# Layer-norm normalisation shared between ScalarE and VectorE, memory-value weights split by contraction half, and weight splits moved earlier around the rotation and preparation steps

A Trainium2 kernel in raw Bass, reviewed for correctness before it was run.

## The reference

~~~python
import math
import jax, jax.numpy as jnp
from jax import lax
import numpy as np
D_MODEL = 1024
BATCH = 1
SEQ = 256
DEPTH = 2
MEM_LEN = 256
XA_HEADS = 4
XA_HEAD_DIM = D_MODEL // XA_HEADS
D_FF = 256 * ((8 * D_MODEL // 3 + 255) // 256)
BRANCH_W = D_MODEL // 2
S5_GROUP = 16
S5_GROUPS = BRANCH_W // S5_GROUP
S5_STATE = 64
LRU_HEADS = 8
LRU_HEAD_DIM = BRANCH_W // LRU_HEADS
LRU_CONV = 4
LRU_C = 8.0
RW_HEAD_DIM = 64
RW_HEADS = BRANCH_W // RW_HEAD_DIM
RW_DECAY_RANK = 64
RW_A_RANK = 64
RW_GATE_RANK = 128
RW_COLS = 3 * BRANCH_W + RW_DECAY_RANK + RW_A_RANK + RW_GATE_RANK
N_BRANCH = 3
IN_COLS = BRANCH_W + 2 * BRANCH_W + RW_COLS + N_BRANCH * D_MODEL
IN_SPLITS = [BRANCH_W, 2 * BRANCH_W, 3 * BRANCH_W, 3 * BRANCH_W + RW_COLS]
RW_SPLITS = [BRANCH_W, 2 * BRANCH_W, 3 * BRANCH_W, 3 * BRANCH_W + RW_DECAY_RANK,
             3 * BRANCH_W + RW_DECAY_RANK + RW_A_RANK]
ALPHA = (2 * DEPTH) ** 0.25
BETA = (8 * DEPTH) ** -0.25
LN_EPS = 1e-5
RW_GN_EPS = 64e-5
kernel_name = "hybrid_s5_rglru_rwkv7_deepnorm_trunk"
F32 = jnp.float32
def layer_norm(x, g, b):
    xf = x.astype(F32)
    mu = jnp.mean(xf, -1, keepdims=True)
    var = jnp.mean(jnp.square(xf - mu), -1, keepdims=True)
    return ((xf - mu) * lax.rsqrt(var + LN_EPS) * g + b).astype(x.dtype)
def swiglu(x, wg, wu, wd):
    return (jax.nn.silu(x @ wg) * (x @ wu)) @ wd
def _lin_op(e1, e2):
    a1, b1 = e1
    a2, b2 = e2
    return a1 * a2, a2 * b1 + b2
def token_shift(z):
    return jnp.pad(z, ((0, 0), (1, 0), (0, 0)))[:, :-1]
def s5_branch(u, lam_re, lam_im, log_dt, b_re, b_im, c_re, c_im, d, glu_w1, glu_w2):
    bsz, seq, _ = u.shape
    uf = u.astype(F32).reshape(bsz, seq, S5_GROUPS, S5_GROUP)
    lam = lax.complex(lam_re.astype(F32), lam_im.astype(F32))
    dt = jnp.exp(log_dt.astype(F32))[:, None]
    lam_bar = jnp.exp(lam * dt)
    b_mat = lax.complex(b_re.astype(F32), b_im.astype(F32))
    c_mat = lax.complex(c_re.astype(F32), c_im.astype(F32))
    b_bar = ((lam_bar - 1.0) / lam)[..., None] * b_mat
    bu = jnp.einsum('bsgc,gpc->bsgp', uf.astype(jnp.complex64), b_bar)
    a_el = jnp.broadcast_to(lam_bar, (1, seq, S5_GROUPS, S5_STATE))
    _, states = lax.associative_scan(_lin_op, (a_el, bu), axis=1)
    y = jnp.real(jnp.einsum('bsgp,gcp->bsgc', states, c_mat))
    y = y + d.astype(F32).reshape(S5_GROUPS, S5_GROUP) * uf
    y = jax.nn.gelu(y.reshape(bsz, seq, BRANCH_W)).astype(u.dtype)
    return (y @ glu_w1) * jax.nn.sigmoid(y @ glu_w2)
def causal_depthwise_conv(x, w, b):
    ch = x.shape[-1]
    out = lax.conv_general_dilated(
        x, w[:, None, :].astype(x.dtype), window_strides=(1,), padding=[(LRU_CONV - 1, 0)],
        dimension_numbers=('NWC', 'WIO', 'NWC'), feature_group_count=ch)
    return out + b
def rglru_branch(zx, zy, conv_w, conv_b, wa, ba, wx, bx, lam, w_out):
    bsz, seq, _ = zx.shape
    xc = causal_depthwise_conv(zx, conv_w, conv_b)
    xh = xc.reshape(bsz, seq, LRU_HEADS, LRU_HEAD_DIM)
    gate_r = jax.nn.sigmoid((jnp.einsum('bshi,hij->bshj', xh, wa).reshape(bsz, seq, BRANCH_W) + ba).astype(F32))
    gate_i = jax.nn.sigmoid((jnp.einsum('bshi,hij->bshj', xh, wx).reshape(bsz, seq, BRANCH_W) + bx).astype(F32))
    log_a = -LRU_C * gate_r * jax.nn.softplus(-lam.astype(F32))
    a = jnp.exp(log_a)
    mult = jnp.sqrt(-jnp.expm1(2.0 * log_a))
    b_in = mult * gate_i * xc.astype(F32)
    _, h = lax.associative_scan(_lin_op, (a, b_in), axis=1)
    y = (h * jax.nn.gelu(zy.astype(F32))).astype(zx.dtype)
    return y @ w_out
def rwkv7_scan(r, w, k, v, a, b):
    bsz, _, h, n = r.shape
    def step(state, inp):
        r_t, w_t, k_t, v_t, a_t, b_t = inp
        sa = jnp.einsum('bhvk,bhk->bhv', state, a_t)
        state = (state * w_t[:, :, None, :] + sa[..., None] * b_t[:, :, None, :]
                 + v_t[..., None] * k_t[:, :, None, :])
        return state, jnp.einsum('bhvk,bhk->bhv', state, r_t)
    xs = tuple(jnp.moveaxis(t, 1, 0) for t in (r, w, k, v, a, b))
    _, ys = lax.scan(step, jnp.zeros((bsz, h, n, n), F32), xs)
    return jnp.moveaxis(ys, 0, 1)
def rwkv7_branch(z, mu, w0, w_up, a0, a_up, g_up, k_k, k_a, r_k, ln_g, ln_b, w_out):
    bsz, seq, _ = z.shape
    z = z + mu * (token_shift(z) - z)
    r, k, v, wd, ad, gd = jnp.split(z, RW_SPLITS, axis=-1)
    w_log = -jax.nn.softplus(-(w0 + jnp.tanh(wd) @ w_up).astype(F32)) - 0.5
    decay = jnp.exp(-jnp.exp(w_log))
    a = jax.nn.sigmoid((a0 + ad @ a_up).astype(F32))
    g = jax.nn.sigmoid(gd) @ g_up
    def heads(t):
        return t.astype(F32).reshape(bsz, seq, RW_HEADS, RW_HEAD_DIM)
    kk = heads(k * k_k)
    kk = kk * lax.rsqrt(jnp.sum(kk * kk, -1, keepdims=True) + 1e-12)
    k = k.astype(F32) * (1.0 + (a - 1.0) * k_a)
    rh, kh, vh, ah, wh = heads(r), heads(k), heads(v), heads(a), heads(decay)
    y = rwkv7_scan(rh, wh, kh, vh, -kk, kk * ah)
    y_mu = jnp.mean(y, -1, keepdims=True)
    y_var = jnp.mean(jnp.square(y - y_mu), -1, keepdims=True)
    y = ((y - y_mu) * lax.rsqrt(y_var + RW_GN_EPS)).reshape(bsz, seq, BRANCH_W) * ln_g + ln_b
    bonus = jnp.sum(rh * kh * r_k, -1, keepdims=True) * vh
    y = (y + bonus.reshape(bsz, seq, BRANCH_W)) * g
    return y.astype(z.dtype) @ w_out
def cross_attention(x, mem, wq, wkv, wo):
    bsz, seq, _ = x.shape
    q = (x @ wq).reshape(bsz, seq, XA_HEADS, XA_HEAD_DIM)
    k, v = jnp.split(mem @ wkv, 2, axis=-1)
    k = k.reshape(bsz, -1, XA_HEADS, XA_HEAD_DIM)
    v = v.reshape(bsz, -1, XA_HEADS, XA_HEAD_DIM)
    s = jnp.einsum('bshd,bmhd->bhsm', q, k).astype(F32) * (XA_HEAD_DIM ** -0.5)
    p = jax.nn.softmax(s, axis=-1).astype(x.dtype)
    o = jnp.einsum('bhsm,bmhd->bshd', p, v).reshape(bsz, seq, D_MODEL)
    return o @ wo
def setup_inputs(seed: int = 0) -> dict:
    key = jax.random.key(seed)
    ks = iter(jax.random.split(key, 64))
    L, D, F, W = DEPTH, D_MODEL, D_FF, BRANCH_W
    G, P, C = S5_GROUPS, S5_STATE, S5_GROUP
    def nrm(shape, scale):
        return jax.random.normal(next(ks), shape, F32) * scale
    def unif(shape, lo, hi):
        return jax.random.uniform(next(ks), shape, F32, lo, hi)
    def gain(shape):
        return 1.0 + nrm(shape, 0.02)
    lru_s = unif((L, W), 0.9, 0.999) ** (1.0 / LRU_C)
    inp = {}
    inp['x'] = nrm((BATCH, SEQ, D), 1.0)
    inp['mem'] = nrm((BATCH, MEM_LEN, D), 1.0)
    inp['ffn1_wg'] = nrm((L, D, F), D ** -0.5)
    inp['ffn1_wu'] = nrm((L, D, F), D ** -0.5)
    inp['ffn1_wd'] = nrm((L, F, D), BETA * F ** -0.5)
    inp['ln1_g'] = gain((L, D))
    inp['ln1_b'] = nrm((L, D), 0.01)
    inp['w_in'] = nrm((L, D, IN_COLS), D ** -0.5)
    inp['s5_lam_re'] = -0.5 + nrm((L, G, P), 0.01)
    inp['s5_lam_im'] = math.pi * jnp.arange(P, dtype=F32) + nrm((L, G, P), 0.01)
    inp['s5_log_dt'] = unif((L, G), math.log(1e-3), math.log(1e-1))
    inp['s5_b_re'] = nrm((L, G, P, C), (2 * C) ** -0.5)
    inp['s5_b_im'] = nrm((L, G, P, C), (2 * C) ** -0.5)
    inp['s5_c_re'] = nrm((L, G, C, P), (2 * P) ** -0.5)
    inp['s5_c_im'] = nrm((L, G, C, P), (2 * P) ** -0.5)
    inp['s5_d'] = nrm((L, W), 1.0)
    inp['s5_glu_w1'] = nrm((L, W, D), W ** -0.5)
    inp['s5_glu_w2'] = nrm((L, W, D), W ** -0.5)
    inp['lru_conv_w'] = nrm((L, LRU_CONV, W), LRU_CONV ** -0.5)
    inp['lru_conv_b'] = nrm((L, W), 0.01)
    inp['lru_wa'] = nrm((L, LRU_HEADS, LRU_HEAD_DIM, LRU_HEAD_DIM), LRU_HEAD_DIM ** -0.5)
    inp['lru_ba'] = nrm((L, W), 0.01)
    inp['lru_wx'] = nrm((L, LRU_HEADS, LRU_HEAD_DIM, LRU_HEAD_DIM), LRU_HEAD_DIM ** -0.5)
    inp['lru_bx'] = nrm((L, W), 0.01)
    inp['lru_lambda'] = jnp.log(lru_s) - jnp.log1p(-lru_s)
    inp['lru_w_out'] = nrm((L, W, D), W ** -0.5)
    inp['rw_mu'] = unif((L, RW_COLS), 0.0, 1.0)
    inp['rw_w0'] = jnp.linspace(-6.0, -1.0, W, dtype=F32) + nrm((L, W), 0.1)
    inp['rw_w_up'] = nrm((L, RW_DECAY_RANK, W), 0.1 * RW_DECAY_RANK ** -0.5)
    inp['rw_a0'] = nrm((L, W), 0.1)
    inp['rw_a_up'] = nrm((L, RW_A_RANK, W), 0.1 * RW_A_RANK ** -0.5)
    inp['rw_g_up'] = nrm((L, RW_GATE_RANK, W), RW_GATE_RANK ** -0.5)
    inp['rw_k_k'] = 0.85 + nrm((L, W), 0.02)
    inp['rw_k_a'] = gain((L, W))
    inp['rw_r_k'] = nrm((L, RW_HEADS, RW_HEAD_DIM), 0.1)
    inp['rw_ln_g'] = gain((L, W))
    inp['rw_ln_b'] = nrm((L, W), 0.01)
    inp['rw_w_out'] = nrm((L, W, D), W ** -0.5)
    inp['mix_w_out'] = nrm((L, D, D), BETA * D ** -0.5)
    inp['ln2_g'] = gain((L, D))
    inp['ln2_b'] = nrm((L, D), 0.01)
    inp['xa_wq'] = nrm((L, D, D), D ** -0.5)
    inp['xa_wkv'] = nrm((L, D, 2 * D), D ** -0.5)
    inp['xa_wo'] = nrm((L, D, D), BETA * D ** -0.5)
    inp['ln3_g'] = gain((L, D))
    inp['ln3_b'] = nrm((L, D), 0.01)
    inp['ffn2_wg'] = nrm((L, D, F), D ** -0.5)
    inp['ffn2_wu'] = nrm((L, D, F), D ** -0.5)
    inp['ffn2_wd'] = nrm((L, F, D), BETA * F ** -0.5)
    inp['ln4_g'] = gain((L, D))
    inp['ln4_b'] = nrm((L, D), 0.01)
    return inp
def reference(x, mem, ffn1_wg, ffn1_wu, ffn1_wd, ln1_g, ln1_b, w_in,
              s5_lam_re, s5_lam_im, s5_log_dt, s5_b_re, s5_b_im, s5_c_re, s5_c_im, s5_d,
              s5_glu_w1, s5_glu_w2,
              lru_conv_w, lru_conv_b, lru_wa, lru_ba, lru_wx, lru_bx, lru_lambda, lru_w_out,
              rw_mu, rw_w0, rw_w_up, rw_a0, rw_a_up, rw_g_up, rw_k_k, rw_k_a, rw_r_k,
              rw_ln_g, rw_ln_b, rw_w_out,
              mix_w_out, ln2_g, ln2_b,
              xa_wq, xa_wkv, xa_wo, ln3_g, ln3_b,
              ffn2_wg, ffn2_wu, ffn2_wd, ln4_g, ln4_b):
    bsz, seq, _ = x.shape
    for l in range(DEPTH):
        x = layer_norm(ALPHA * x + 0.5 * swiglu(x, ffn1_wg[l], ffn1_wu[l], ffn1_wd[l]), ln1_g[l], ln1_b[l])
        z = x @ w_in[l]
        z_s5, z_lx, z_ly, z_rw, z_gate = jnp.split(z, IN_SPLITS, axis=-1)
        y_s5 = s5_branch(z_s5, s5_lam_re[l], s5_lam_im[l], s5_log_dt[l], s5_b_re[l], s5_b_im[l],
                         s5_c_re[l], s5_c_im[l], s5_d[l], s5_glu_w1[l], s5_glu_w2[l])
        y_lru = rglru_branch(z_lx, z_ly, lru_conv_w[l], lru_conv_b[l], lru_wa[l], lru_ba[l],
                             lru_wx[l], lru_bx[l], lru_lambda[l], lru_w_out[l])
        y_rw = rwkv7_branch(z_rw, rw_mu[l], rw_w0[l], rw_w_up[l], rw_a0[l], rw_a_up[l], rw_g_up[l],
                            rw_k_k[l], rw_k_a[l], rw_r_k[l], rw_ln_g[l], rw_ln_b[l], rw_w_out[l])
        gates = jax.nn.sigmoid(z_gate.reshape(bsz, seq, N_BRANCH, D_MODEL))
        merged = gates[:, :, 0] * y_s5 + gates[:, :, 1] * y_lru + gates[:, :, 2] * y_rw
        x = layer_norm(ALPHA * x + merged @ mix_w_out[l], ln2_g[l], ln2_b[l])
        x = layer_norm(ALPHA * x + cross_attention(x, mem, xa_wq[l], xa_wkv[l], xa_wo[l]), ln3_g[l], ln3_b[l])
        x = layer_norm(ALPHA * x + 0.5 * swiglu(x, ffn2_wg[l], ffn2_wu[l], ffn2_wd[l]), ln4_g[l], ln4_b[l])
    return x
_drawn_inputs = setup_inputs
def setup_inputs(seed=0):
    import zlib
    import numpy as np
    out = dict(_drawn_inputs(seed))
    spreads = {}
    factors = {'ln1_b': 3.478,
     's5_lam_re': 64.0,
     's5_lam_im': 64.0,
     's5_log_dt': 64.0,
     's5_b_re': 64.0,
     's5_b_im': 64.0,
     's5_c_re': 64.0,
     's5_c_im': 64.0,
     'lru_conv_b': 8.0,
     'lru_ba': 200.0,
     'lru_bx': 64.0,
     'rw_w_up': 8.0,
     'rw_a0': 8.0,
     'rw_a_up': 8.0,
     'rw_k_k': 130.291,
     'rw_k_a': 8.0,
     'rw_ln_g': 8.0,
     'rw_ln_b': 35.707,
     'ln2_b': 3.469,
     'ln3_b': 3.683,
     'ln4_b': 3.533}
    for name, (base, spread) in spreads.items():
        noise = np.random.default_rng([zlib.crc32(name.encode()), seed]).standard_normal(out[name].shape)
        drawn = base * np.exp(spread * noise) if base else spread * noise
        out[name] = __import__('jax').numpy.asarray(drawn.astype(out[name].dtype))
    for name, factor in factors.items():
        out[name] = (out[name] * factor).astype(out[name].dtype)
    return out
~~~

## The kernel before

This version passed the check below.

Parts that the change does not touch are left out, as marked.

~~~python
from contextlib import ExitStack
import concourse.bass as bass
import numpy as np
from concourse import mybir
ALU = mybir.AluOpType
ACT = mybir.ActivationFunctionType
AX = mybir.AxisListType
F32 = mybir.dt.float32
F32R = mybir.dt.float32r
P = 128
D = 1024
T = 256
M = 256
L = 2
F = 2816
W = 512
NF = F // P
ND = D // P
NW = W // P
NT = T // P
NS = 16
C = 64
NC = T // C
NQ = NW * NC
XH = 4
RW0 = 3 * W
RWT = 14
GATE0 = RW0 + RWT * P
ALPHA = (2 * L) ** 0.25
LN_EPS = 1e-5
GN_EPS = 64e-5
RAW = 3
SPLIT = 2
PIECE = 1024
EDEC = float(np.exp(-0.5))
MAGIC = 1.5 * 2.0 ** 23
TWO_PI = 2.0 * np.pi
PI_A = 6.28125
PI_B = float(np.float32(TWO_PI - PI_A).view(np.uint32) & np.uint32(0xFFFFF000)) and float(
    np.array([np.float32(TWO_PI - PI_A).view(np.uint32) & np.uint32(0xFFFFF000)], np.uint32).view(np.float32)[0])
PI_C = float(TWO_PI - PI_A - PI_B)
ROWS_A = [("lam_re", NS), ("lam_im", NS), ("log_dt", NS), ("s5_d", NW), ("conv_w", 4 * NW), ("conv_b", NW),
          ("ba", NW), ("bx", NW), ("lam", NW), ("mu", RWT), ("w0", NW), ("a0", NW), ("k_k", NW), ("k_a", NW),
          ("r_k", NW), ("gn_g", NW), ("gn_b", NW)]
ROWS_B = [(f"ln{n}_{x}", ND) for n in range(4) for x in "gb"]
CONST = [("ident", P), ("heads", P), ("maskG", P), ("strict", C)] + \
        [(f"off{b}", C) for b in (1, 2, 4, 8, 16, 32)] + \
        [("eye2", C), ("time", T), ("reset", T), ("half_state", 2), ("half_chan", 2), ("cols", 8)]
def columns(rows, start=0):
    at, where = start, {}
    for name, n in rows:
# ... lines 52 to 54 left out
CCOL, NCONST = columns(CONST)
PCOL_A, NA = columns(ROWS_A)
PCOL_B, NB = columns(ROWS_B, P)
# ... lines 58 to 97 left out
BANKS_OF = {"rowsT": 1, "memT": 4, "bcT": 4, "lnT": 4, "g0": 1, "u0": 1, "g1": 1, "u1": 1, "z": 1, "gate": 1, "w1": 2, "w2": 2,
            "lru": 2, "rw": 2, "k": 1, "v": 1, "q": 1, "attn": 1}
NOT_WEIGHTS = ("attn", "rowsT", "bcT", "memT", "lnT")
PLAN = plan()
FFN_KINDS = "gud"
PIECES = [(kind, j, m) for kind, j in PLAN if kind not in NOT_WEIGHTS for m in range(2)]
INDEX = {x: n for n, x in enumerate(PIECES)}
PLAIN = ("w1", "w2", "lru", "rw")
SPLIT_AT = {}
LO_AT = {}
# ... lines 108 to 112 left out
SPLITS = list(SPLIT_AT)
ROTA = [(x, b) for x in PLAN for b in range(BANKS_OF.get(x[0], 0))]
ROTA_AT = {x: n for n, x in enumerate(ROTA)}
ZORD = [x[1] for x in PLAN if x[0] == "z"]
def trunk(nc, io, consts, out):
    with ExitStack() as ctx:
# ... lines 119 to 128 left out
        def sem(name):
            s = nc.alloc_semaphore(name)
# ... lines 131 to 166 left out
        HALF_PI, TINY, GNE, NEG_HALF, LNE, ONE, ZERO = (ccol(k) for k in range(7))
# ... lines 168 to 176 left out
        BK = view(reg_a, 4096, NW, NC, 2, C)
# ... lines 178 to 182 left out
        G = view(reg_r, 0, NQ * 2, P)
        BKtok = view(reg_r, 4096, NQ, P)
        SV = view(reg_r, 6144, NC, 8, C)
# ... lines 186 to 190 left out
        V_AT = 1024 + 8 * (T + 1)
        LX_AT = 1024 + RWT * (T + 1)
# ... lines 193 to 205 left out
        AR = view(work, 0, NW, NC, 2, C)
# ... lines 207 to 217 left out
        bt_tmp = [view(work, 11776 + 256 * i, NS, 16) for i in range(2)]
        xf = view(work, 6144, ND, T)
        qT = view(work, 4096, ND, T)
        merged_r = [rounded("merged_hi", w_at, 7168, ND, T), rounded("merged_lo", w_at, 9216, ND, T)]
        s5m = view(work, 0, 2, 2, T)
        s5v = view(work, 1024, 2, T)
# ... lines 224 to 227 left out
        col = {}
        at = [0]
        def small_cols(name, n):
            col[name] = small[:, at[0]:at[0] + n]
            at[0] += n
            return col[name]
        stats = [small_cols(f"stats{t}", 12) for t in range(NT)]
        mv = [small_cols(f"mv{t}", 2) for t in range(NT)]
        vare = [small_cols(f"vare{t}", 1) for t in range(NT)]
        rstd = [small_cols(f"rstd{t}", 1) for t in range(NT)]
        dt_, xr, rho, th, em, den = (small_cols(n, NS) for n in ("dt", "xr", "rho", "th", "em", "den"))
        ang, rnd, phi, s1, c1, aab = (small_cols(n, NS) for n in ("ang", "rnd", "phi", "s1", "c1", "aab"))
        nre, nim, fr, fi, t1, t2 = (small_cols(n, NS) for n in ("nre", "nim", "fr", "fi", "t1", "t2"))
        dt_raw = small_cols("dt_raw", 2)
        u_, w_, w2_, pl = (small_cols(n, NW) for n in ("u", "w", "w2", "pl"))
        sp8, sp8n, omka, alam = (small_cols(n, NW) for n in ("sp8", "sp8n", "omka", "alam"))
        pC = small_cols("pC", NQ).rearrange("p (t c) -> p t c", t=NW)
        nmax, rsum, rinv = (small_cols(n, 2 * XH) for n in ("nmax", "rsum", "rinv"))
        assert at[0] <= 512
        banks = [ctx.enter_context(nc.psum_tensor(f"bank{b}", [P, 512], F32)) for b in range(8)]
        def bank(b, *dims):
# ... lines 249 to 251 left out
            return banks[b][:, :].rearrange(f"p ({' '.join(names)}) -> p {' '.join(names)}",
                                            **{x: d for x, d in zip(names[1:], dims[1:])})
        def rota(kind, j, b=0):
            return ROTA_AT[((kind, j), b)] % 4
        s_pre = nc.alloc_semaphore("prologue_loaded")
        s_preT = nc.alloc_semaphore("prologue_turned")
        s_preX = nc.alloc_semaphore("prologue_split")
        s_preA = nc.alloc_semaphore("prologue_act")
        s_preD = nc.alloc_semaphore("prologue_dve")
        s_zero = nc.alloc_semaphore("zeros_written")
        s_end = nc.alloc_semaphore("layer_ended")
        s_go = {e: nc.alloc_semaphore(f"next_layer_{e}") for e in ("pe", "act", "dve", "pool")}
        s_out = nc.alloc_semaphore("output_stored")
        s_head = [nc.alloc_semaphore(f"first_weights_loaded{i}") for i in range(RAW)]
# ... lines 266 to 278 left out
        s_lnw = sem("ln_weights_loaded")
        s_memld = sem("memory_loaded")
        s_rowsT = sem("parameter_rows_turned")
        s_pcol = sem("parameter_columns")
        s_silu = sem("silu_done")
        s_h = sem("hidden_done")
        s_lny = sem("ln_residual_read")
        s_lnv = sem("ln_variance")
        s_lnr = sem("ln_rstd")
        s_lnx = sem("ln_normalised")
        s_lnT = sem("ln_turned")
        s_xTa = sem("xT_from_act")
        s_xTd = sem("xT_from_dve")
        s_xg = sem("x_tok_gain_applied")
        s_p1 = sem("prep_dve")
        s_p2 = sem("prep_act")
        s_p3 = sem("prep_pool")
        s_bcT = sem("bc_turned")
        s_bce = sem("bc_evac_act")
# ... lines 298 to 379 left out
        CLEAR = range(sems[0].num, sems[-1].num + 1)
# ... lines 381 to 416 left out
        def source(l, kind, j, m):
            def rows(w, k0, nk, c0, n):
                part = w[l, bass.ds(k0 * P, nk * P), bass.ds(c0, n)]
                return part.rearrange("(k p) n -> p k n", p=P), nk, n
            if kind in PLAIN:
                w = {"w1": "s5_glu_w1", "w2": "s5_glu_w2", "lru": "lru_w_out", "rw": "rw_w_out"}[kind]
                return rows(io[w], 0, NW, 512 * j + 256 * m, 256)
            if kind in ("d0", "d1", "mix", "wo"):
                w = {"d0": "ffn1_wd", "d1": "ffn2_wd", "mix": "mix_w_out", "wo": "xa_wo"}[kind]
                return rows(io[w], j * 2 + m, 1, 0, D)
            w, c0 = {"g0": ("ffn1_wg", 0), "u0": ("ffn1_wu", 0), "g1": ("ffn2_wg", 0), "u1": ("ffn2_wu", 0),
                     "z": ("w_in", 0), "gate": ("w_in", GATE0), "k": ("xa_wkv", 0), "v": ("xa_wkv", D),
                     "q": ("xa_wq", 0)}[kind]
            return rows(io[w], 0, ND, j * 256 + (c0 + P * m), P)
        def slot(ring, i, nk, cols):
            return ring[:, i * PIECE:i * PIECE + nk * cols].rearrange("p (k n) -> p k n", k=nk)
        def loaded(eng, n):
            if n < RAW:
                eng.wait_ge(s_head[n], 16)
                eng.sem_clear(s_head[n])
            else:
# ... lines 438 to 462 left out
        def _(sp):
            sp.dma_start(cst[:, 0:NCONST], consts).then_inc(s_pre, 16)
            sp.dma_start(xtok, io["x"][0].rearrange("(t p) d -> p t d", p=P)).then_inc(s_pre, 16)
            def first_pieces(l):
                for n in range(RAW):
# ... lines 468 to 507 left out
            def layer(l):
                def piece(n, step=0):
                    kind, j, m = PIECES[n]
                    if n - RAW in LO_AT:
# ... lines 512 to 516 left out
                    sp.dma_start(slot(raw, n % RAW, nk, cols), src).then_inc(s_w[n % RAW], 16)
                def ffn(i, first, peeled):
                    n0 = INDEX[(f"g{i}", 0, 0)]
                    n1 = n0 + 4 + 2 * len(FFN_KINDS) * peeled
# ... lines 521 to 552 left out
            layer_over()
            sp.dma_start(out[0].rearrange("(t p) d -> p t d", p=P), xtok).then_inc(s_out, 16)
            sp.wait_ge(s_out, 16)
        @block.tensor
        def _(pe):
            mm = nc.tensor.matmul
            def claim(kind, j, b=0):
                r = ROTA_AT[((kind, j), b)]
                if r >= 4:
                    s, v = released(*ROTA[r - 4])
                    pe.wait_ge(s, v)
                return banks[r % 4]
            def take(kind, j, m):
                n = INDEX[(kind, j, m)]
                who, i = LO_AT[n]
                pe.wait_ge(s_lo[who], i + 1)
                _, nk, cols = source(0, kind, j, m)
                return [slot(ring, SPLIT_AT[n] % SPLIT, nk, cols) for ring in (ring_hi, ring_lo)]
            def mm3(o, a, b, first, last):
                mm(o, a[0], b[0], start=first, stop=False)
                mm(o, a[0], b[1], start=False, stop=False)
                return mm(o, a[1], b[0], start=False, stop=last)
            def half_chunk(kind, j, m, src, ln=None):
                if kind in PLAIN:
                    n = INDEX[(kind, j, m)]
                    loaded(pe, n)
                    w, o = slot(raw, n % RAW, NW, 256), claim(kind, j, m)
                    for c in range(2):
                        for k in range(NW):
                            last = mm(o[:, c * T:(c + 1) * T], w[:, k, c * P:(c + 1) * P], src[:, k, :],
                                      start=(k == 0), stop=(k == NW - 1))
                else:
                    if m == 0:
                        claim(kind, j)
                    o = banks[rota(kind, j)]
                    w = take(kind, j, m)
                    for i, k in enumerate((0, 1, 4, 5, 2, 3, 6, 7)):
                        if ln is not None and i % 2 == 0:
                            wait_xT(ln, k // 2)
                        last = mm3(o[:, m * T:(m + 1) * T], [x[:, k, :] for x in w], [x[:, k, :] for x in src],
                                   i == 0, i == ND - 1)
                last.then_inc(s_piece, 1)
            def by_channel(kind, j, src, ln=None):
                half_chunk(kind, j, 0, src, ln)
                half_chunk(kind, j, 1, src)
            def token_piece(kind, j, m, src, first, last_chunk):
                w = take(kind, j, m)
                end = last_chunk and m == 1
                for t in range(NT):
                    for h in range(2):
# ... lines 603 to 606 left out
                last.then_inc(s_piece, 1)
            def by_token(kind, j, src, first, last_chunk):
                for m in range(2):
                    token_piece(kind, j, m, src, first, last_chunk)
            def ffn(i):
                for kind, j in ffn_items(i):
                    if kind[0] in "gu":
                        by_channel(kind, j, xT, 2 if (kind, j) == ("g1", 0) else None)
                    elif kind == "rowsT":
                        o = claim("rowsT", 0)
                        pe.wait_ge(s_par, 16 * N_PAR_DMA)
                        pe.wait_ge(s_dtx, 1)
# ... lines 619 to 621 left out
                    elif kind == "bcT":
                        pe.wait_ge(s_p3, 4)
                        for b, src in enumerate(b_bd + c_bd):
                            o = claim("bcT", 0, b)
                            for t in range(NW):
                                last = nc.tensor.transpose(o[:, t * P:(t + 1) * P], src[:, t, :], ident)
                            last.then_inc(s_bcT, 1)
                    else:
                        if i == 1 and j == 0:
                            pe.wait_ge(s_lny, 3 * NT)
                        pe.wait_ge(s_hl, i * (NF // 2) + j + 1)
                        by_token(kind, j, hT, j == 0, j == NF // 2 - 1)
            def ln_turn(n):
                os = [claim("lnT", n, b) for b in range(4)]
                for t in range(NT):
                    pe.wait_ge(s_lnx, NT * n + t + 1)
                    for d in range(ND):
                        last = nc.tensor.transpose(os[d // 2][:, (d % 2) * T + t * P:(d % 2) * T + (t + 1) * P],
                                                   xtok[:, t, d * P:(d + 1) * P], ident)
                    last.then_inc(s_lnT, 1)
            def wait_xT(n, b):
                if b < 2:
                    pe.wait_ge(s_xTa, 2 * n + b + 1)
                    pe.wait_ge(s_xTp, 2 * n + b + 1)
                else:
                    pe.wait_ge(s_xTd, 2 * n + b - 1)
            pe.wait_ge(s_pre, 32)
            for t in range(NT):
                for d in range(ND):
                    last = nc.tensor.transpose(banks[d // 2][:, (d % 2) * T + t * P:(d % 2) * T + (t + 1) * P],
                                               xtok[:, t, d * P:(d + 1) * P], ident)
            last.then_inc(s_preT, 1)
            pe.wait_ge(s_preX, 2)
            with pe.Fori(0, L) as l:
# ... lines 656 to 696 left out
                s5_out(NS - 1)
                def gate(j):
                    by_channel("gate", j, xT)
                gate(0)
# ... lines 701 to 819 left out
                for c in range(NC):
# ... lines 821 to 852 left out
                    for h in range(8):
# ... lines 854 to 856 left out
                        o = banks[4 + par][r, 256 + t * C:256 + (t + 1) * C]
                        last = mm(o, SV[:, c, h, :], G[:, 2 * q + par, C:P], start=(t == 0), stop=(c == 0),
                                  skip_group_check=True)
                    if c >= 1:
                        for h in range(8):
                            t, par = h // 2, h % 2
                            r = slice(C * par, C * par + C)
                            last = mm(banks[4 + par][r, 256 + t * C:256 + (t + 1) * C], S0[c % 2][r, t, :],
                                      AR[r, t, c, 1, :], start=False, stop=True, skip_group_check=True)
                    last.then_inc(s_y, 1)
                pe.wait_ge(s_ye, 2 * NC)
                for h in range(2):
                    last = mm(banks[4 + h][:, :], const("heads"), yT[:, 2 * h:2 * h + 2, :], start=True, stop=True)
                last.then_inc(s_mean, 1)
                pe.wait_ge(s_memld, 16)
                os = [claim("memT", 0, b) for b in range(4)]
                for b in range(4):
                    for d in (2 * b, 2 * b + 1):
                        for t in range(2):
                            last = nc.tensor.transpose(os[b][:, (d % 2) * M + t * P:(d % 2) * M + (t + 1) * P],
                                                       memtok[:, t, d * P:(d + 1) * P], ident)
                    last.then_inc(s_memT, 1)
                pe.wait_ge(s_memTl, 4)
                def memory_values(j):
                    claim("v", j)
                    o = banks[rota("v", j)]
                    for m in range(2):
                        w = take("v", j, m)
                        for t in range(2):
                            for k in range(ND):
                                last = mm3(o[:, t * 256 + m * P:t * 256 + (m + 1) * P],
                                           [x[:, k, t * P:(t + 1) * P] for x in memT], [x[:, k, :] for x in w],
                                           k == 0, k == ND - 1)
                        last.then_inc(s_piece, 1)
                by_channel("k", 0, memT)
                pe.wait_ge(s_ysq, 1)
                for h in range(2):
                    last = mm(banks[6 + h][:, :], const("heads"), wk[1][:, 2 * h:2 * h + 2, :], start=True, stop=True)
                last.then_inc(s_var, 1)
                for j in range(1, 4):
                    by_channel("k", j, memT)
                memory_values(0)
                pe.wait_ge(s_yrw, 1)
# ... lines 900 to 909 left out
                def scores(h):
                    pe.wait_ge(s_q, h + 1)
                    if h == 0:
                        pe.wait_ge(s_kv, 8)
                    o = claim("attn", h)
                    for t in range(NT):
                        for d in range(2):
                            last = mm(o[:, t * M:(t + 1) * M], qT[:, 2 * h + d, t * P:(t + 1) * P],
                                      kmT[:, 2 * h + d, :], start=(d == 0), stop=(d == 1))
                    last.then_inc(s_sc, 1)
# ... lines 920 to 964 left out
        def _(act):
            st = Steps(act, c_act)
            def f(o, i, func, **kw):
                return nc.scalar.activation(o, i, func, **kw)
            hi_at = [0]
            def hi_to(kind, j, m=1, ahead=0):
                while hi_at[0] <= split_index(kind, j, m, ahead):
                    i = hi_at[0]
                    if i >= SPLIT:
                        act.wait_ge(s_piece, SPLITS[i - SPLIT] + 1)
                    loaded(act, SPLITS[i])
                    st.mark(f(split_flat(ring_hi, i), raw_flat(SPLITS[i]), ACT.Copy), s_hi)
                    hi_at[0] += 1
            def ln(n):
                act.wait_ge(s_lnT, NT * n + NT)
                for b in range(2):
                    src = bank(rota("lnT", n, b), 2, T)
                    for m in range(2):
                        d = 2 * b + m
                        ins = f(xf[:, d, :], src[:, m, :], ACT.Identity, scale=pc(f"ln{n}_g", d), bias=pc(f"ln{n}_b", d))
                    st.then(ins)
                    st.mark(f(xT[0][:, 2 * b:2 * b + 2, :], xf[:, 2 * b:2 * b + 2, :], ACT.Copy), s_xTa)
            def silu(i, j):
                hi_to(f"u{i}", j, 0)
                done_chunk(act, f"g{i}", j)
                if i * (NF // 2) + j >= 2:
                    act.wait_ge(s_h, i * (NF // 2) + j - 1)
                st.mark(f(sil[j % 2], banks[rota(f"g{i}", j)][:, :], ACT.Silu), s_silu)
            def hidden_hi(i, j):
                hi_to(f"u{i}", j, 1, ahead=2)
                act.wait_ge(s_h, i * (NF // 2) + j + 1)
                st.mark(f(hT[0][:, 2 * j:2 * j + 2, :].rearrange("p a t -> p (a t)"), htmp[j % 2], ACT.Copy), s_hh)
            def rotation(q):
                act.wait_ge(s_rot, 4 * q + 1)
                sl = slice(4 * q, 4 * q + 4)
                st.mark(f(sinT[:, sl, :], rot[0], ACT.Sin, scale=float(np.pi)), s_rots)
                act.wait_ge(s_rot, 4 * q + 2)
                st.mark(f(cosT[:, sl, :], rot[1], ACT.Sin, scale=-float(np.pi), bias=HALF_PI), s_rots)
            act.wait_ge(s_preT, 1)
            for b in range(2):
                ins = f(xf[:, 2 * b:2 * b + 2, :], bank(b, 2, T), ACT.Copy)
            ins.then_inc(s_preA, 1)
            act.wait_ge(s_preA, 1)
            f(xT[0][:, 0:4, :], xf[:, 0:4, :], ACT.Copy).then_inc(s_preA, 1)
            with act.Fori(0, L) as l:
                def prep1():
                    act.wait_ge(s_pcol, 1)
                    st.mark(f(dt_, pc("log_dt", 0, NS), ACT.Exp), s_p2)
                    act.wait_ge(s_p1, 1)
                    st.mark(f(u_, alam, ACT.Exp, scale=-1.0), s_p2)
                def prep2():
                    act.wait_ge(s_p1, 2)
                    st.mark(f(rho, xr, ACT.Exp), s_p2)
                    st.mark(f(th, xr, ACT.Tanh, scale=0.5), s_p2)
                def prep3():
                    act.wait_ge(s_p1, 3)
                    st.mark(f(s1, ang, ACT.Sin, scale=0.5), s_p2)
                    st.mark(f(c1, aab, ACT.Sin, scale=-0.5, bias=HALF_PI), s_p2)
                def prep_evac():
                    for b in range(4):
                        dst = view(bT if b < 2 else cT, 512 * (b % 2), 512)
                        act.wait_ge(s_bcT, b + 1)
                        ins = f(dst, banks[rota("bcT", 0, b)][:, :], ACT.Copy, scale=-1.0 if b == 3 else 1.0)
                        st.mark(ins, s_bce)
                steps = {2: [prep1], 4: [prep2, prep3], 5: [lambda: rotation(0)], 7: [lambda: rotation(1)],
                         9: [prep_evac, lambda: rotation(2)]}
                for j in range(NF // 2):
                    if j in steps:
                        hi_to("g0", j)
                    for g in steps.get(j, ()):
                        g()
                    silu(0, j)
                    hidden_hi(0, j)
                rotation(3)
                def ln_weights(n):
                    if n:
                        act.wait_ge(s_xg, 2 * NT * n)
                    if n == 1:
                        act.wait_ge(s_yrw, 1)
                    for k, x in enumerate("gb"):
                        act.dma_start(lnbc[:, k, :], io[f"ln{n + 1}_{x}"][l].unsqueeze(0).to_broadcast([P, D]))\
                            .then_inc(s_lnw, 16)
                ln_weights(0)
# ... lines 1048 to 1054 left out
                for j in ZORD:
                    hi_to("z", j, ahead=1)
                    done_chunk(act, "z", j)
                    func = ACT.Gelu_apprx_tanh if j in (4, 5) else ACT.Copy
                    st.mark(f(dst[j], bank(rota("z", j), 2, T), func), s_z)
                hi_to("gate", 0)
                for t in range(NW):
                    act.wait_ge(s_y5d, t + 1)
                    st.mark(f(zu[:, t, :], zu[:, t, :], ACT.Gelu_apprx_tanh), s_ys5)
                def gate_evac(j):
                    done_chunk(act, "gate", j)
                    if j >= 4:
                        act.wait_ge(s_m, j - 3)
# ... lines 1068 to 1139 left out
                for i in range(5):
# ... lines 1141 to 1151 left out
                    turned(X_bd, i + 3)
                act.dma_start(memtok, io["mem"][0].rearrange("(t p) d -> p t d", p=P)).then_inc(s_memld, 16)
                for c in range(NC):
                    hi_to("gate", 8 + c)
# ... lines 1156 to 1257 left out
        def _(dve):
# ... lines 1259 to 1262 left out
            def lo_to(kind, j, m=1, ahead=0):
                while lo_at[0] <= split_index(kind, j, m, ahead):
                    i = lo_at[0]
                    if LO_AT[SPLITS[i]][0] == "dve":
                        dve.wait_ge(s_hi, i + 1)
                        st.mark(tt(split_flat(ring_lo, i), raw_flat(SPLITS[i]), split_flat(ring_hi, i), ALU.subtract),
                                s_lo["dve"])
                    lo_at[0] += 1
            def ln(n, kind, j, scale, after, within=()):
                if n:
                    dve.wait_ge(s_xg, 2 * NT * n)
                for t in range(NT):
                    for h in range(2):
                        if t == 0 or h == 0:
                            dve.wait_ge(s_acc, 3 * n + 2 * t + h + 1)
                        else:
                            done_chunk(dve, kind, j)
                        x = xtok[:, t, 512 * h:512 * h + 512]
                        ins = stt(x, banks[4 + 2 * t + h][:, :], scale, x, ALU.mult, ALU.add)
                        if h == 1:
                            st.then(ins, s_lny)
                        else:
                            st.then(ins)
                    for h in range(2):
                        st.then(v.bn_stats(stats[t][:, 6 * h:6 * h + 6], xtok[:, t, 512 * h:512 * h + 512]))
                    st.then(v.bn_aggr(mv[t], stats[t]))
                    st.mark(ts(vare[t], mv[t][:, 1:2], LNE, None, ALU.add), s_lnv)
                    if within:
                        lo_to(*within[t])
                for t in range(NT):
                    dve.wait_ge(s_lnr, NT * n + t + 1)
                    st.mark(ts(xtok[:, t, :], xtok[:, t, :], mv[t][:, 0:1], rstd[t], ALU.subtract, ALU.mult), s_lnx)
                for piece in after:
                    lo_to(*piece)
                dve.wait_ge(s_lnT, NT * n + NT)
                for b in range(2, 4):
                    src, sl = bank(rota("lnT", n, b), 2, T), slice(2 * b, 2 * b + 2)
                    for m in range(2):
                        d = 2 * b + m
                        ins = ts(xf[:, d, :], src[:, m, :], pc(f"ln{n}_g", d), pc(f"ln{n}_b", d), ALU.mult, ALU.add)
                    st.then(ins)
                    st.then(v.tensor_copy(xT[0][:, sl, :], xf[:, sl, :]))
                    st.mark(tt(xT[1][:, sl, :], xf[:, sl, :], xT[0][:, sl, :], ALU.subtract), s_xTd)
            def hidden(i, j):
                lo_to(f"u{i}", j, 1, 1)
                dve.wait_ge(s_silu, i * (NF // 2) + j + 1)
                if i * (NF // 2) + j >= 2:
                    dve.wait_ge(s_hl, i * (NF // 2) + j - 1)
                done_chunk(dve, f"u{i}", j)
                st.mark(tt(htmp[j % 2], sil[j % 2], banks[rota(f"u{i}", j)][:, :], ALU.mult), s_h)
            dve.wait_ge(s_preT, 1)
            for b in range(2, 4):
# ... lines 1315 to 1318 left out
            dve.wait_ge(s_preD, 2)
            tt(xT[1][:, 4:8, :], xf[:, 4:8, :], xT[0][:, 4:8, :], ALU.subtract).then_inc(s_preX, 1)
            def prep():
                dve.wait_ge(s_rowsT, 1)
# ... lines 1323 to 1327 left out
            def prep_a():
# ... lines 1329 to 1336 left out
                st.then(stt(aab, ang, -1.0, ang, ALU.mult, ALU.max), s_p1)
                st.then(ts(phi, ang, 1.0 / TWO_PI, None, ALU.mult))
                lo_to("g0", 3)
                dve.wait_ge(s_p2, 2)
                st.then(ts(w_, u_, 2.0, None, ALU.add))
                st.then(v.reciprocal(w_, w_))
                st.then(tt(w_, w_, u_, ALU.mult))
                st.then(tt(w2_, w_, w_, ALU.mult))
                st.then(ts(pl, w2_, 1.0 / 19.0, None, ALU.mult))
                for k in range(17, 1, -2):
                    st.then(stt(pl, pl, 1.0 / k, w2_, ALU.add, ALU.mult))
                st.then(stt(pl, pl, 1.0, w_, ALU.add, ALU.mult))
                lo_to("u0", 3, 0)
                st.then(ts(u_, lam, -1.0, 0.0, ALU.mult, ALU.max))
                st.then(stt(pl, pl, 2.0, u_, ALU.mult, ALU.add))
                v.tensor_scalar(sp8, pl, 8.0, None, ALU.mult)
                v.tensor_scalar(sp8n, pl, -8.0, None, ALU.mult)
                st.then(ts(omka, pc("k_a", 0, NW), -1.0, 1.0, ALU.mult, ALU.add))
            def prep_b():
                lre, lim = pc("lam_re", 0, NS), pc("lam_im", 0, NS)
                dve.wait_ge(s_p2, 6)
                st.then(stt(em, rho, 1.0, th, ALU.add, ALU.mult))
                st.then(tt(t1, s1, s1, ALU.mult))
                st.then(ts(t2, t1, -2.0, 1.0, ALU.mult, ALU.add))
                st.then(tt(t2, em, t2, ALU.mult))
                st.then(stt(nre, t1, -2.0, t2, ALU.mult, ALU.add))
                st.then(stt(t1, s1, 2.0, c1, ALU.mult, ALU.mult))
                st.then(tt(nim, rho, t1, ALU.mult))
                st.then(tt(t1, lre, lre, ALU.mult))
                st.then(tt(t2, lim, lim, ALU.mult))
                st.then(tt(den, t1, t2, ALU.add))
                st.then(v.reciprocal(den, den))
                st.then(tt(t1, nre, lre, ALU.mult))
                st.then(tt(t2, nim, lim, ALU.mult))
                st.then(tt(t1, t1, t2, ALU.add))
                st.then(tt(fr, t1, den, ALU.mult))
                st.then(tt(t1, nim, lre, ALU.mult))
                st.then(tt(t2, nre, lim, ALU.mult))
                st.then(tt(t1, t1, t2, ALU.subtract))
                st.then(tt(fi, t1, den, ALU.mult), s_p1)
            def rotation_angle(q):
                j, sl = 2 * q + 4, slice(4 * q, 4 * q + 4)
                time = const("time").unsqueeze(1).to_broadcast([P, 4, T])
                turns = phi[:, sl].unsqueeze(2).to_broadcast([P, 4, T])
                st.then(tt(rot[0], time, turns, ALU.mult))
                st.then(ts(rot[1], rot[0], MAGIC, None, ALU.add))
                lo_to("g0", j)
                st.then(ts(rot[1], rot[1], MAGIC, None, ALU.subtract))
                st.then(tt(rot[0], rot[0], rot[1], ALU.subtract), s_rot)
                st.then(stt(rot[1], rot[0], -1.0, rot[0], ALU.mult, ALU.max), s_rot)
            def rotation_combine(q, before, within):
                sl = slice(4 * q, 4 * q + 4)
                lo_to(*before)
                dve.wait_ge(s_rots, 2 * q + 2)
                st.then(stt(rot[2], sinT[:, sl, :], -2.0, sinT[:, sl, :], ALU.mult, ALU.mult))
                lo_to(*within)
                st.then(stt(sinT[:, sl, :], sinT[:, sl, :], 2.0, cosT[:, sl, :], ALU.mult, ALU.mult), s_rot)
                st.then(ts(cosT[:, sl, :], rot[2], 1.0, None, ALU.add), s_rot)
            with dve.Fori(0, L) as l:
                st.n.clear()
                for j in range(NF // 2):
                    lo_to("g0", j, 0)
                    if j == 2:
                        prep()
                    if j == 3:
# ... lines 1402 to 1404 left out
                    if j in (5, 7, 9):
                        rotation_combine((j - 5) // 2, ("g0", j), ("u0", j, 0))
                    if j == 5:
                        prep_b()
                    hidden(0, j)
                rotation_combine(3, ("d0", NF // 2 - 2), ("d0", NF // 2 - 1, 0))
                lo_to("d0", NF // 2 - 1)
                lo_to("z", ZORD[0], 0)
                ln(0, "d0", NF // 2 - 1, 0.5 / ALPHA, [("z", ZORD[0])])
                def s5_forward(s):
                    dve.wait_ge(s_bu, s + 1)
# ... lines 1416 to 1689 left out
                ln(2, "wo", 3, 1.0 / ALPHA, [("g1", 0)])
                for j in range(NF // 2):
                    hidden(1, j)
                lo_to("d1", NF // 2 - 1)
                ln(3, "d1", NF // 2 - 1, 0.5 / ALPHA, [])
                dve.wait_ge(s_lnw, 32 * 4)
                for k, op in enumerate((ALU.mult, ALU.add)):
                    st.then(tt(xtok[:, 1, :], xtok[:, 1, :], lnbc[:, k, :], op))
                layer_end(dve, "dve")
        @block.gpsimd
        def _(pool):
            st = Steps(pool, c_pool)
            g = nc.gpsimd
            tt = g.tensor_tensor
            g.memset(wgate[:, :], 0.0).then_inc(s_zero, 1)
            def ln(n):
                for t in range(NT):
                    pool.wait_ge(s_lnv, NT * n + t + 1)
                    st.then(tt(rstd[t], vare[t], NEG_HALF, ALU.pow), s_lnr)
                pool.wait_ge(s_lnw, 32 * (n + 1))
                for b in range(2):
                    pool.wait_ge(s_xTa, 2 * n + b + 1)
                    sl = slice(2 * b, 2 * b + 2)
                    st.mark(tt(xT[1][:, sl, :], xf[:, sl, :], xT[0][:, sl, :], ALU.subtract), s_xTp)
                for t in range(NT if n < 3 else 1):
                    pool.wait_ge(s_lnT, NT * n + t + 1)
                    st.then(tt(xtok[:, t, :], xtok[:, t, :], lnbc[:, 0, :], ALU.mult), s_xg)
                    st.then(tt(xtok[:, t, :], xtok[:, t, :], lnbc[:, 1, :], ALU.add), s_xg)
            def gate_lo(j, m):
                n = INDEX[("gate", j, m)]
                i = SPLIT_AT[n]
                pool.wait_ge(s_hi, i + 1)
                st.then(tt(split_flat(ring_lo, i), raw_flat(n), split_flat(ring_hi, i), ALU.subtract), s_lo["pool"])
            def hidden_lo(i, j):
                pool.wait_ge(s_hh, i * (NF // 2) + j + 1)
                hi, lo = (x[:, 2 * j:2 * j + 2, :].rearrange("p a t -> p (a t)") for x in hT)
                st.mark(tt(lo, htmp[j % 2], hi, ALU.subtract), s_hl)
            pool.wait_ge(s_preA, 2)
            tt(xT[1][:, 0:4, :], xf[:, 0:4, :], xT[0][:, 0:4, :], ALU.subtract).then_inc(s_preX, 1)
            pool.wait_ge(s_preX, 2)
            with pool.Fori(0, L) as l:
# ... lines 1731 to 1811 left out
N_PAR_DMA = len(ROWS_A) + len(ROWS_B)
_INS = ['x', 'mem', 'ffn1_wg', 'ffn1_wu', 'ffn1_wd', 'ln1_g', 'ln1_b', 'w_in', 's5_lam_re', 's5_lam_im', 's5_log_dt',
# ... lines 1814 to 1817 left out
def kernel(**inputs):
# ... lines 1819 to 1822 left out
    for name in _INS:
        a = np.ascontiguousarray(inputs[name])
        arrays[f"in_{name}_dram"] = a
        io[name] = nc.dram_tensor(f"in_{name}_dram", a.shape, mybir.dt.from_np(a.dtype), kind="ExternalInput").ap()
    c = constants()
    arrays["constants_dram"] = c
    consts = nc.dram_tensor("constants_dram", c.shape, F32, kind="ExternalInput").ap()
    out = nc.dram_tensor("out_0_dram", (1, T, D), F32, kind="ExternalOutput").ap()
# ... lines 1831 to 1834 left out
~~~

## The change

The change takes work off VectorE in each layer norm. GpSimd also forms `nbias = -mean * rstd`, so ScalarE can normalise the first token tile and half of the second as `x * rstd + nbias`, leaving VectorE 512 columns. The value projection of the memory now loads each weight piece as four k-blocks by 256 columns, so each matmul streams 256 columns and both pieces accumulate into one bank. Weight hi/lo splits are issued earlier, between the sine and cosine steps and inside `prep_b`, so TensorE waits less for its next piece.

~~~diff
--- before.py
+++ after.py
@@ -233,8 +233,9 @@
             return col[name]
         stats = [small_cols(f"stats{t}", 12) for t in range(NT)]
         mv = [small_cols(f"mv{t}", 2) for t in range(NT)]
         vare = [small_cols(f"vare{t}", 1) for t in range(NT)]
+        nbias = [small_cols(f"nbias{t}", 1) for t in range(NT)]
         rstd = [small_cols(f"rstd{t}", 1) for t in range(NT)]
         dt_, xr, rho, th, em, den = (small_cols(n, NS) for n in ("dt", "xr", "rho", "th", "em", "den"))
         ang, rnd, phi, s1, c1, aab = (small_cols(n, NS) for n in ("ang", "rnd", "phi", "s1", "c1", "aab"))
         nre, nim, fr, fi, t1, t2 = (small_cols(n, NS) for n in ("nre", "nim", "fr", "fi", "t1", "t2"))
@@ -284,9 +285,10 @@
         s_h = sem("hidden_done")
         s_lny = sem("ln_residual_read")
         s_lnv = sem("ln_variance")
         s_lnr = sem("ln_rstd")
-        s_lnx = sem("ln_normalised")
+        s_lnx = sem("ln_normalised_dve")
+        s_lnxa = sem("ln_normalised_act")
         s_lnT = sem("ln_turned")
         s_xTa = sem("xT_from_act")
         s_xTd = sem("xT_from_dve")
         s_xg = sem("x_tok_gain_applied")
@@ -423,10 +425,12 @@
                 return rows(io[w], 0, NW, 512 * j + 256 * m, 256)
             if kind in ("d0", "d1", "mix", "wo"):
                 w = {"d0": "ffn1_wd", "d1": "ffn2_wd", "mix": "mix_w_out", "wo": "xa_wo"}[kind]
                 return rows(io[w], j * 2 + m, 1, 0, D)
+            if kind == "v":
+                return rows(io["xa_wkv"], ND // 2 * m, ND // 2, D + 256 * j, 256)
             w, c0 = {"g0": ("ffn1_wg", 0), "u0": ("ffn1_wu", 0), "g1": ("ffn2_wg", 0), "u1": ("ffn2_wu", 0),
-                     "z": ("w_in", 0), "gate": ("w_in", GATE0), "k": ("xa_wkv", 0), "v": ("xa_wkv", D),
+                     "z": ("w_in", 0), "gate": ("w_in", GATE0), "k": ("xa_wkv", 0),
                      "q": ("xa_wq", 0)}[kind]
             return rows(io[w], 0, ND, j * 256 + (c0 + P * m), P)
         def slot(ring, i, nk, cols):
             return ring[:, i * PIECE:i * PIECE + nk * cols].rearrange("p (k n) -> p k n", k=nk)
@@ -567,12 +571,12 @@
                 who, i = LO_AT[n]
                 pe.wait_ge(s_lo[who], i + 1)
                 _, nk, cols = source(0, kind, j, m)
                 return [slot(ring, SPLIT_AT[n] % SPLIT, nk, cols) for ring in (ring_hi, ring_lo)]
-            def mm3(o, a, b, first, last):
-                mm(o, a[0], b[0], start=first, stop=False)
-                mm(o, a[0], b[1], start=False, stop=False)
-                return mm(o, a[1], b[0], start=False, stop=last)
+            def mm3(o, a, b, first, last, **kw):
+                mm(o, a[0], b[0], start=first, stop=False, **kw)
+                mm(o, a[0], b[1], start=False, stop=False, **kw)
+                return mm(o, a[1], b[0], start=False, stop=last, **kw)
             def half_chunk(kind, j, m, src, ln=None):
                 if kind in PLAIN:
                     n = INDEX[(kind, j, m)]
                     loaded(pe, n)
@@ -633,9 +637,11 @@
                         by_token(kind, j, hT, j == 0, j == NF // 2 - 1)
             def ln_turn(n):
                 os = [claim("lnT", n, b) for b in range(4)]
                 for t in range(NT):
-                    pe.wait_ge(s_lnx, NT * n + t + 1)
+                    pe.wait_ge(s_lnxa, NT * n + t + 1)
+                    if t == 1:
+                        pe.wait_ge(s_lnx, n + 1)
                     for d in range(ND):
                         last = nc.tensor.transpose(os[d // 2][:, (d % 2) * T + t * P:(d % 2) * T + (t + 1) * P],
                                                    xtok[:, t, d * P:(d + 1) * P], ident)
                     last.then_inc(s_lnT, 1)
@@ -877,17 +883,17 @@
                                                        memtok[:, t, d * P:(d + 1) * P], ident)
                     last.then_inc(s_memT, 1)
                 pe.wait_ge(s_memTl, 4)
                 def memory_values(j):
-                    claim("v", j)
-                    o = banks[rota("v", j)]
+                    o = claim("v", j)
                     for m in range(2):
                         w = take("v", j, m)
                         for t in range(2):
-                            for k in range(ND):
-                                last = mm3(o[:, t * 256 + m * P:t * 256 + (m + 1) * P],
-                                           [x[:, k, t * P:(t + 1) * P] for x in memT], [x[:, k, :] for x in w],
-                                           k == 0, k == ND - 1)
+                            for k in range(ND // 2):
+                                last = mm3(o[:, t * 256:(t + 1) * 256],
+                                           [x[:, ND // 2 * m + k, t * P:(t + 1) * P] for x in memT],
+                                           [x[:, k, :] for x in w], m == 0 and t == 0 and k == 0,
+                                           m == 1 and k == ND // 2 - 1, skip_group_check=True)
                         last.then_inc(s_piece, 1)
                 by_channel("k", 0, memT)
                 pe.wait_ge(s_ysq, 1)
                 for h in range(2):
@@ -975,8 +981,12 @@
                     loaded(act, SPLITS[i])
                     st.mark(f(split_flat(ring_hi, i), raw_flat(SPLITS[i]), ACT.Copy), s_hi)
                     hi_at[0] += 1
             def ln(n):
+                for t in range(NT):
+                    act.wait_ge(s_lnr, NT * n + t + 1)
+                    x = xtok[:, t, 512 * t:]
+                    st.mark(f(x, x, ACT.Identity, scale=rstd[t], bias=nbias[t]), s_lnxa)
                 act.wait_ge(s_lnT, NT * n + NT)
                 for b in range(2):
                     src = bank(rota("lnT", n, b), 2, T)
                     for m in range(2):
@@ -993,12 +1003,13 @@
             def hidden_hi(i, j):
                 hi_to(f"u{i}", j, 1, ahead=2)
                 act.wait_ge(s_h, i * (NF // 2) + j + 1)
                 st.mark(f(hT[0][:, 2 * j:2 * j + 2, :].rearrange("p a t -> p (a t)"), htmp[j % 2], ACT.Copy), s_hh)
-            def rotation(q):
+            def rotation(q, *piece):
                 act.wait_ge(s_rot, 4 * q + 1)
                 sl = slice(4 * q, 4 * q + 4)
                 st.mark(f(sinT[:, sl, :], rot[0], ACT.Sin, scale=float(np.pi)), s_rots)
+                hi_to(*piece)
                 act.wait_ge(s_rot, 4 * q + 2)
                 st.mark(f(cosT[:, sl, :], rot[1], ACT.Sin, scale=-float(np.pi), bias=HALF_PI), s_rots)
             act.wait_ge(s_preT, 1)
             for b in range(2):
@@ -1025,18 +1036,18 @@
                         dst = view(bT if b < 2 else cT, 512 * (b % 2), 512)
                         act.wait_ge(s_bcT, b + 1)
                         ins = f(dst, banks[rota("bcT", 0, b)][:, :], ACT.Copy, scale=-1.0 if b == 3 else 1.0)
                         st.mark(ins, s_bce)
-                steps = {2: [prep1], 4: [prep2, prep3], 5: [lambda: rotation(0)], 7: [lambda: rotation(1)],
-                         9: [prep_evac, lambda: rotation(2)]}
+                steps = {2: [prep1], 4: [prep2, prep3], 5: [lambda: rotation(0, "u0", 5, 0)],
+                         7: [lambda: rotation(1, "u0", 7, 0)], 9: [prep_evac, lambda: rotation(2, "u0", 9, 0)]}
                 for j in range(NF // 2):
                     if j in steps:
                         hi_to("g0", j)
                     for g in steps.get(j, ()):
                         g()
                     silu(0, j)
                     hidden_hi(0, j)
-                rotation(3)
+                rotation(3, "d0", NF // 2 - 1, 0)
                 def ln_weights(n):
                     if n:
                         act.wait_ge(s_xg, 2 * NT * n)
                     if n == 1:
@@ -1288,11 +1299,11 @@
                     st.then(v.bn_aggr(mv[t], stats[t]))
                     st.mark(ts(vare[t], mv[t][:, 1:2], LNE, None, ALU.add), s_lnv)
                     if within:
                         lo_to(*within[t])
-                for t in range(NT):
-                    dve.wait_ge(s_lnr, NT * n + t + 1)
-                    st.mark(ts(xtok[:, t, :], xtok[:, t, :], mv[t][:, 0:1], rstd[t], ALU.subtract, ALU.mult), s_lnx)
+                dve.wait_ge(s_lnr, NT * n + NT)
+                x = xtok[:, 1, 0:512]
+                st.mark(ts(x, x, mv[1][:, 0:1], rstd[1], ALU.subtract, ALU.mult), s_lnx)
                 for piece in after:
                     lo_to(*piece)
                 dve.wait_ge(s_lnT, NT * n + NT)
                 for b in range(2, 4):
@@ -1360,13 +1371,15 @@
                 st.then(ts(t2, t1, -2.0, 1.0, ALU.mult, ALU.add))
                 st.then(tt(t2, em, t2, ALU.mult))
                 st.then(stt(nre, t1, -2.0, t2, ALU.mult, ALU.add))
                 st.then(stt(t1, s1, 2.0, c1, ALU.mult, ALU.mult))
+                lo_to("u0", 5)
                 st.then(tt(nim, rho, t1, ALU.mult))
                 st.then(tt(t1, lre, lre, ALU.mult))
                 st.then(tt(t2, lim, lim, ALU.mult))
                 st.then(tt(den, t1, t2, ALU.add))
                 st.then(v.reciprocal(den, den))
+                lo_to("u0", 5, 1, 1)
                 st.then(tt(t1, nre, lre, ALU.mult))
                 st.then(tt(t2, nim, lim, ALU.mult))
                 st.then(tt(t1, t1, t2, ALU.add))
                 st.then(tt(fr, t1, den, ALU.mult))
@@ -1386,11 +1399,11 @@
                 st.then(stt(rot[1], rot[0], -1.0, rot[0], ALU.mult, ALU.max), s_rot)
             def rotation_combine(q, before, within):
                 sl = slice(4 * q, 4 * q + 4)
                 lo_to(*before)
+                lo_to(*within)
                 dve.wait_ge(s_rots, 2 * q + 2)
                 st.then(stt(rot[2], sinT[:, sl, :], -2.0, sinT[:, sl, :], ALU.mult, ALU.mult))
-                lo_to(*within)
                 st.then(stt(sinT[:, sl, :], sinT[:, sl, :], 2.0, cosT[:, sl, :], ALU.mult, ALU.mult), s_rot)
                 st.then(ts(cosT[:, sl, :], rot[2], 1.0, None, ALU.add), s_rot)
             with dve.Fori(0, L) as l:
                 st.n.clear()
@@ -1704,9 +1717,10 @@
             g.memset(wgate[:, :], 0.0).then_inc(s_zero, 1)
             def ln(n):
                 for t in range(NT):
                     pool.wait_ge(s_lnv, NT * n + t + 1)
-                    st.then(tt(rstd[t], vare[t], NEG_HALF, ALU.pow), s_lnr)
+                    st.then(tt(rstd[t], vare[t], NEG_HALF, ALU.pow))
+                    st.then(g.tensor_scalar(nbias[t], mv[t][:, 0:1], rstd[t], -1.0, ALU.mult, ALU.mult), s_lnr)
                 pool.wait_ge(s_lnw, 32 * (n + 1))
                 for b in range(2):
                     pool.wait_ge(s_xTa, 2 * n + b + 1)
                     sl = slice(2 * b, 2 * b + 2)
~~~

## The check

The check is the build for the chip, then a run in the instruction-level simulator with its race detector on. The run must end, and the outputs must be finite and agree with the reference within bounds. The ways it can end:

A. it passes
B. a data race: two accesses to the same memory (SBUF, PSUM or DRAM) that nothing orders, a PSUM bank conflict among them
C. a semaphore race: a wait that different increments can meet, or an increment or clear that is not ordered with a wait and can change what the wait sees
D. deadlock or hang: instructions wait on each other for ever, whether the build finds the cycle, the simulator stops, or the run times out
E. NaN or inf turns up in an output or on the way
F. wrong values: finite, but they differ from the reference by more than the check allows
G. a read of memory that was never written or still holds another tile's data, or an access out of bounds
H. the build refuses the kernel: no space, an operand or instruction that the hardware rules do not allow, or a check of the builder such as low-precision accumulation
I. the chip stops the program with an error

## The review, before the run

**Layer norm, ordering of `xtok`.** ScalarE writes `xtok[:, t, 512 * t:]`: all 1024 columns for t=0 and 512:1024 for t=1. VectorE writes `xtok[:, 1, 0:512]`. The ranges are disjoint and cover both tiles.
- ScalarE waits `s_lnr >= NT*n+t+1`. GpSimd raises `s_lnr` only after `s_lnv`, and VectorE marks `s_lnv` after its residual writes, `bn_stats` and `bn_aggr` have each been waited for. While ScalarE writes tile 0, VectorE touches only tile 1.
- TensorE waits `s_lnxa` 2n+1 before turning tile 0. Before tile 1 it waits `s_lnxa` 2n+2 and `s_lnx` n+1. ScalarE marks twice per norm and VectorE once, so the totals of 8 and 4 per layer match.
- GpSimd's gain writes wait on `s_lnT`. VectorE's last gain on tile 1 comes after its own `s_lnT` wait. Both therefore follow ScalarE's writes through TensorE.

**`nbias`, `rstd`, `mv`.** The `rstd` write is now `st.then` with no named semaphore, so it completes before the `nbias` instruction reads it. `s_lnr` rises on `nbias`, so both columns are ready. GpSimd's next write of them follows its `s_lnT` waits, and at n=3 the layer end. VectorE rewrites `mv` only after `s_lnr` reached 2n+2. `small` holds 396 of 512 columns.

**Could ScalarE arrive late and block `ln_turn`?** This edge is new. The work after each `ln_turn` (z, q, g1) needs `xT`, which ScalarE's `ln` itself produces. ScalarE therefore cannot already have been waiting there for a later piece. VectorE's `within` splits already had to be fed before ScalarE's `ln`, because `s_lnT` depended on them.

**Rotation reordering, j=5.** The pieces run d3, g5, u5, d4 over a two-slot split ring.
- VectorE's top-of-trip `lo_to("g0", 5, 0)` lets TensorE finish g5 half 0.
- ScalarE does the sine, since `s_rot` 1 was raised at j=4. It then splits u5 half 0, which needs only g5 half 0, and then does the cosine.
- VectorE takes the low parts of g5 half 1 and u5 half 0, then waits `s_rots` 2. There is no cycle.
- The raw slot for u5 half 0 needs the low split of d3 half 1, which the top-of-trip call already covers.
- j=7 repeats this. At j=9 `prep_evac` still precedes the new split. After the loop, d10 half 0 needs d9 half 0, whose low part exists.

**`prep_b` insertions.** This is the place deserving the least trust. `lo_to("u0", 5)` needs ScalarE through `silu(0, 5)`, which waits `s_h` 4, already given by `hidden(0, 3)`. `lo_to("u0", 5, 1, 1)` reaches d4 half 0 and needs u5 half 0 done on TensorE. That needs `s_hl` 4 for d3, and the old code already required it before `prep_b` through u5 half 0. So a GpSimd wait on the last `s_p1` gains no new cycle. ScalarE's wait for `s_h` 6 comes after it has supplied these high parts.

**Value projection.** A piece is 4 × 256 = 1024 elements, equal to `PIECE`. Rows start at 512m and columns at D + 256j. `memT` is indexed `ND // 2 * m + k`, which matches.
- The output layout is still t*256 plus the column, so evacuation is unchanged, and `s_piece` still rises once per m.
- Only m=0, t=0, k=0 starts. The Trainium skill's PSUM page says a starting matmul clears the written bits of the whole 2 KiB bank on the quadrants it writes. So t=1 first overwrites, and m=1 accumulates into both halves. The y matmuls with `start=(t == 0)` already rely on this.
- No other start hits that bank inside the chunk. `skip_group_check=True` covers the interleaving.

**Numerics.** `x*rstd - mean*rstd` differs from the old form only by rounding. The value sums keep the same k order.

**Build.** `g.tensor_scalar` takes one column pointer and one immediate, all fp32 in SBUF, so it should be legal. A use of `s_lnx` with the old counts in the hidden lines would hang, but nothing shown suggests one.

Chances: A 0.87, B 0.02, C 0.01, D 0.04, E 0.01, F 0.02, G 0.01, H 0.02, I 0.00.

Forecast: A

## The result

The version passed the check.

## Why

The run passed with the race detector on, so the new orderings and sums hold there. No earlier try or partial run is shown, so the slips below are reasoned from the code and were not run.

**`xtok` now has two normalising writers.** ScalarE writes `xtok[:, t, 512 * t:]`, which is all of tile 0 and columns 512:1024 of tile 1. VectorE writes `xtok[:, 1, 0:512]`. The ranges are disjoint and complete.

Both writers start from `s_lnr`, which follows VectorE's residual and statistics steps. TensorE waits `s_lnxa` at `NT * n + t + 1`, and for tile 1 also `s_lnx` at `n + 1`.
- With the old `s_lnx` count kept, the wait for 2 in the first norm would never be met, because VectorE now marks once per norm.
- Without the `s_lnx` wait, TensorE could read columns 0:512 of tile 1 while VectorE writes them.

**`nbias` is made from `rstd` on GpSimd.** The `rstd` write no longer raises `s_lnr`. The semaphore sits on the `nbias` instruction, so one value covers both columns. Left on the `rstd` write, it would let ScalarE read `nbias` too early, and in the first norm before any write. The formula is consistent: `-mean * rstd` as bias with `rstd` as scale equals `(x - mean) * rstd` up to rounding.

**The value projection keeps two sums open in one bank.** Columns 0:256 and 256:512 are both left half done after m=0 and finished in m=1. The only starting matmul is `m == 0 and t == 0 and k == 0`. It clears the written bits of the whole bank, so t=1 overwrites on its first touch and every later matmul adds.

The old code could start every group because each group was complete before the next began. Had the new code started at `m == 0 and k == 0` for each t, the start of t=1 would have cleared t=0's bits. The m=1 matmuls would then have overwritten t=0's first half-sum: finite, wrong values.

The shapes agree as well. A piece is 4 × 256 = `PIECE` elements, rows begin at 512m, and `memT` is read at `ND // 2 * m + k`. The bank still holds token tile t at `t*256`, with the same column order as before.

**The splits issued earlier.**
- `rotation` places `hi_to` before the cosine that VectorE awaits through `s_rots`. With `SPLIT = 2`, the high part of u0 chunk 5 half 0 needs g0 chunk 5 half 0 to be finished, if the two chunks are neighbours in the plan. Its low part comes from `lo_to("g0", j, 0)` at the top of VectorE's trip.
- VectorE's `lo_to(*within)` now precedes the `s_rots` wait.
- In `prep_b`, `lo_to("u0", 5, 1, 1)` is the same call with which `hidden(0, 5)` opens, only earlier.
- Had ScalarE's new call reached two pieces further while `within` stayed after the `s_rots` wait, ScalarE would have waited for TensorE, TensorE for the low part, and VectorE for the cosine.

**Not settled.** `plan()`, the class `Steps` and GpSimd's layer body are left out. The exact piece order, and what `st.then` waits for, are inferred. Nothing shown tells whether the change saves time.

## On a chip

No chip run is shown. The Trainium skill's PSUM page reports as measured on trn2 that a starting matmul clears the whole bank on its quadrants, which supports the two sums sharing one bank. Left open are the timing gain and rounding on silicon, on which nothing is shown.

## The review in hindsight

The forecast of A was right. What decided it was checking the layer-norm and value-projection edges one by one: `s_lnxa` twice and `s_lnx` once per norm against TensorE's waits, `s_lnr` moved to the `nbias` instruction, and a single starting matmul in the value bank. The precedent of the y matmuls with `start=(t == 0)` was apt, since that code was already in the version that passed.

One weakness is real. The review says "The pieces run d3, g5, u5, d4" as a fact, though the plan that fixes this order is left out. Its argument for `prep_b`, the place it trusted least, rests on that order. Part of the argument could have come from shown code alone: `hidden(0, 5)` opens with `lo_to(f"u{i}", j, 1, 1)`, so VectorE already had to make the same pieces in that trip. Only the remaining `prep_b` steps and the last `s_p1` were put behind it. Whether a GpSimd wait on `s_p1` could close a cycle still depended on code left out, and the 4 per cent on D reflects that fairly.

## What to carry to other kernels

When one producer is split over two engines, recount every wait on the old semaphore, and raise the shared signal only once all of the values it now covers have been written. When a sum in PSUM is cut into passes that interleave with a neighbour in the same bank, keep the sums on disjoint columns and let only the first matmul issued in each bank and quadrant start, because each start clears the written bits of the whole bank on its quadrants. When a producer call is moved ahead of a step another engine awaits, check that everything that engine must supply for it, directly or through a third engine, is issued before that engine's wait.
